# A change to a kernel

A Trainium2 kernel in raw Bass. Each change is traced through the code before it is run; then its result is given, and at the end why.

## The inputs

From the reference program:

~~~python
D_MODEL = 1024
BATCH = 1
SEQ = 1024
DEPTH = 2
GRID_W = 64
CTX_LEN = 256
RET_HEADS = 8
RET_DK = 64
RET_DV = 64
QK_WIDTH = RET_HEADS * RET_DK
RET_WIDTH = RET_HEADS * RET_DV
CONV_CH = 512
CONV_WIDTH = 31
MIX_WIDTH = RET_WIDTH + CONV_CH
D_FF = 4 * D_MODEL
CHUNK = 128
ROPE_BASE = 10000.0
LN_EPS = 1e-5
DEEPNORM_ALPHA = (2 * DEPTH) ** 0.25
DEEPNORM_BETA = (8 * DEPTH) ** -0.25
Q_OFF = 0
K_OFF = Q_OFF + QK_WIDTH
V_OFF = K_OFF + QK_WIDTH
G_OFF = V_OFF + RET_WIDTH
A_OFF = G_OFF + RET_WIDTH
B_OFF = A_OFF + CONV_CH
IN_WIDTH = B_OFF + CONV_CH
kernel_name = 'hybrid_retention_conformer_dit'
_drawn_inputs = setup_inputs
def setup_inputs(seed: int = 0) -> dict:
    key = jax.random.key(seed)
    ks = jax.random.split(key, 22)
    f32 = jnp.float32
    def nrm(k, shape, s):
        return jax.random.normal(k, shape, f32) * s
    base_rate = jnp.log(-jnp.log1p(-(2.0 ** (-5.0 - jnp.arange(RET_HEADS, dtype=f32)))))
    v_scale = jnp.ones((IN_WIDTH,), f32).at[V_OFF:G_OFF].set(DEEPNORM_BETA)
    return {
        'x': nrm(ks[0], (BATCH, SEQ, D_MODEL), 1.0),
        'c': nrm(ks[1], (BATCH, D_MODEL), 1.0),
        'ctx': nrm(ks[2], (BATCH, CTX_LEN, D_MODEL), 1.0),
        'c_ctx': nrm(ks[3], (D_MODEL,), 1.0),
        'w_ada': nrm(ks[4], (DEPTH, D_MODEL, 6 * D_MODEL), 0.5 * D_MODEL ** -0.5),
        'b_ada': nrm(ks[5], (DEPTH, 6 * D_MODEL), 0.01),
        'w_in': nrm(ks[6], (DEPTH, D_MODEL, IN_WIDTH), D_MODEL ** -0.5) * v_scale,
        'ret_log_rate_fwd': base_rate + nrm(ks[7], (DEPTH, RET_HEADS), 0.1),
        'ret_log_rate_bwd': base_rate + nrm(ks[8], (DEPTH, RET_HEADS), 0.1),
        'ret_gn_w': 1.0 + nrm(ks[9], (DEPTH, RET_WIDTH), 0.02),
        'ret_gn_b': nrm(ks[10], (DEPTH, RET_WIDTH), 0.02),
        'conv_w': nrm(ks[11], (DEPTH, CONV_WIDTH, CONV_CH), CONV_WIDTH ** -0.5),
        'conv_b': nrm(ks[12], (DEPTH, CONV_CH), 0.02),
        'conv_ln_w': 1.0 + nrm(ks[13], (DEPTH, CONV_CH), 0.02),
        'conv_ln_b': nrm(ks[14], (DEPTH, CONV_CH), 0.02),
        'w_out': nrm(ks[15], (DEPTH, MIX_WIDTH, D_MODEL), DEEPNORM_BETA * MIX_WIDTH ** -0.5),
        'ln1_w': 1.0 + nrm(ks[16], (DEPTH, D_MODEL), 0.02),
        'ln1_b': nrm(ks[17], (DEPTH, D_MODEL), 0.02),
        'w_ff1': nrm(ks[18], (DEPTH, D_MODEL, D_FF), D_MODEL ** -0.5),
        'w_ff2': nrm(ks[19], (DEPTH, D_FF, D_MODEL), DEEPNORM_BETA * D_FF ** -0.5),
        'ln2_w': 1.0 + nrm(ks[20], (DEPTH, D_MODEL), 0.02),
        'ln2_b': nrm(ks[21], (DEPTH, D_MODEL), 0.02),
    }
def setup_inputs(seed=0):
    import zlib
    import numpy as np
    out = dict(_drawn_inputs(seed))
    spreads = {}
    factors = {'b_ada': 6.312,
     'ret_log_rate_fwd': 22.648,
     'ret_log_rate_bwd': 22.712,
     'ret_gn_w': 41.925,
     'ret_gn_b': 41.938,
     'conv_b': 8.0,
     'conv_ln_w': 34.129,
     'conv_ln_b': 34.402}
    for name, (base, spread) in spreads.items():
        noise = np.random.default_rng([zlib.crc32(name.encode()), seed]).standard_normal(out[name].shape)
        drawn = base * np.exp(spread * noise) if base else spread * noise
        out[name] = jnp.asarray(drawn.astype(out[name].dtype))
    for name, factor in factors.items():
        out[name] = (out[name] * factor).astype(out[name].dtype)
    return out
~~~

## The kernel

This version passes the check below. Parts that the changes do not touch are left out, as marked.

~~~python
from contextlib import ExitStack
import numpy as np
import concourse.bass as bass
from concourse import mybir
from concourse.alu_op_type import AluOpType as ALU
F32 = mybir.dt.float32
F32R = mybir.dt.float32r
ACT = mybir.ActivationFunctionType
AX = mybir.AxisListType
P = 128
D = 1024
KT = D // P
DEPTH = 2
CTX_TILES, LAT_TILES = 2, 8
NT = CTX_TILES + LAT_TILES
NTOK = NT * P
HEADS, DK = 8, 64
# ... lines 18 to 20 left out
REACH = TAPS // 2
FF = 4 * D
# ... lines 23 to 27 left out
UNIT = 1024
BLK = 256
NBLK = FF // BLK
RING = 6
IN_UNITS, OUT_UNITS = 24, 8
LAYER_UNITS = IN_UNITS + OUT_UNITS + 4 * NBLK
UT = REACH + CTX_TILES * P + 2 * REACH + LAT_TILES * P + REACH
def tiles_of(layer):
    return list(range(0 if layer < DEPTH - 1 else CTX_TILES, NT))
def chunks_of(layer):
    lat = [(CTX_TILES, 4), (CTX_TILES + 4, 4)]
    return ([(0, CTX_TILES)] if layer < DEPTH - 1 else []) + lat
GROUPS = [("AB", 0), ("AB", 1), ("Q", 0), ("AB", 2), ("Q", 1), ("AB", 3), ("Q", 2), ("Q", 3)]
UNIT_OF = {group: sum(2 if kind == "AB" else 4 for kind, _ in GROUPS[:i]) for i, group in enumerate(GROUPS)}
PROJ_BANKS = 3
ADA_FIRST = 2
ADA_OWN = list(range(ADA_FIRST, 6))
# ... lines 45 to 49 left out
def mix_in_plan(layer):
    tiles = tiles_of(layer)
    runs = len(chunks_of(layer))
    steps = []
    for kind, i in GROUPS:
# ... lines 55 to 60 left out
        kind = group[0] if group[0] == "Q" else "BA"[u - UNIT_OF[group]]
        return max(n for n, st in enumerate(steps) if st[:2] == (kind, group[1]))
# ... lines 63 to 68 left out
    pieces = [(s, k) for s in (() if layer else ADA_OWN) for k in range(KT)]
    finished, stored, pause, consumed = [], [], 2, False
    while n < len(steps) or posts or len(valued) < PAIRS * len(tiles) or pieces or finished or stored:
# ... lines 72 to 90 left out
        else:
            following = [x for x in ready if x not in scored][:1]
# ... lines 93 to 98 left out
        while evacs and evacs[0] <= n:
            kind, p, t = steps[evacs[0]]
            if kind == "Q" and p and t in tiles and (p - 1, t) not in valued:
# ... lines 102 to 109 left out
        while posts and k < 2 and evac_at.get(posts[0], n) < n:
            kind, p, t = steps[posts[0]]
            plan.append(("post", posts.pop(0)))
            k += 1
            if t == NT - 1:
# ... lines 115 to 121 stand in the diff
            while b < len(chain) and room > 0:
                room -= P * chunks_of(layer)[chain[b][1]][1] // 2
                b += 1
            plan.append(("taps", ct, a, b))
# ... lines 126 to 144 left out
def shape_constants():
# ... lines 146 to 148 left out
    cols = np.stack([-(i + 1), -(P - i), -(P - 1 - i), -i], axis=1)
# ... lines 150 to 162 left out
    runs = len(chunks_of(l))
    conv_steps, q_tiles, ret_steps = 4 * runs, PAIRS * NT, PAIRS * n
    t_in, t_mlp = (1 + runs if l else runs) * KT, runs * KT
    hidden, shares = 2 * runs * NBLK, 2 * n * NBLK
# ... lines 167 to 176 left out
        small_in=96 if l else 32, mod2_in=64, conv_in=80, rope_in=32, rows_in=96, gate_in=64, gate2_in=32, ln2_in=32, cv_st=64,
# ... lines 178 to 193 left out
def build(nc, x, c, ctx, c_ctx, w_ada, b_ada, w_in, rate_f, rate_b, gn_w, gn_b, conv_w, conv_b,
          cln_w, cln_b, w_out, ln1_w, ln1_b, w_ff1, w_ff2, ln2_w, ln2_b, const_cols, const_rope, out):
    es = ExitStack()
    with es:
# ... lines 198 to 211 left out
        x_hi, x_lo = x_hl[:, 0], x_hl[:, 1]
# ... lines 213 to 216 left out
        raw = sb("raw", [P, 2, UNIT])
        KEEP, Y_SIZE = 656, 6400
        WORK = KEEP + NT * D + Y_SIZE
        work = sb("work", [P, WORK])
        def carver(at, limit):
            state = [at]
            def take(*shape):
                n = int(np.prod(shape))
                piece = work[:, state[0]:state[0] + n]
                state[0] += n
                assert state[0] <= limit, (state[0], limit)
                if len(shape) == 2:
                    piece = piece.rearrange("p (a b) -> p a b", b=shape[1])
                elif len(shape) == 3:
                    piece = piece.rearrange("p (a b c) -> p a b c", b=shape[1], c=shape[2])
                return piece
            return take
# ... lines 234 to 244 left out
        modc = keep(4, 2, KT)
# ... lines 246 to 252 left out
        XA = KEEP
        YA = XA + NT * D
        X = work[:, XA:YA].rearrange("p (t d) -> p t d", d=D)
# ... lines 256 to 271 left out
        q_diag = diag_both[:, 0:4 * P].rearrange("p (a b) -> p a b", a=2)
        s_diag = diag_both[:, 4 * P:].rearrange("p (a b) -> p a b", a=2)
        inter = m(2 * P)
        o_out = m(2, P)
# ... lines 276 to 282 stand in the diff
        g_in = y(2, 512)
        cv_in = y(2, 4, P)
        sq = y(512)
        z_t = y(512)
        ln1_rows = work[:, YA:YA + 2 * D].rearrange("p (a b) -> p a b", b=D)
        y = carver(YA, WORK)
# ... lines 289 to 293 left out
        ln2_rows = ada_whole
# ... lines 295 to 298 left out
        banks = [es.enter_context(nc.psum_tensor(f"bank{i}", [P, 512], F32)) for i in range(8)]
# ... lines 300 to 304 left out
        w_high, w_ready, w_used = sem("w_high"), sem("w_ready"), sem("w_used")
# ... lines 306 to 314 left out
        S = {name: sem(name) for name in counts}
# ... lines 316 to 323 left out
        BEFORE = [counted_before(l) for l in range(DEPTH)]
        PLANS = [mix_in_plan(l) for l in range(DEPTH)]
        def group_of_unit(u):
            return max((g for g in GROUPS if UNIT_OF[g] <= u), key=UNIT_OF.get)
        def unit_parts(l, u):
            if u < IN_UNITS:
                kind, i = group = group_of_unit(u)
                if kind == "AB":
                    at = (5, 4)[u - UNIT_OF[group]] * 512 + i * P
# ... lines 333 to 353 left out
        def fetch(act, parity, parts):
            for cols, src in parts:
                dst = raw[:, parity, cols]
                if len(src.shape) == 3:
                    dst = dst.rearrange("p (a b) -> p a b", b=src.shape[2])
                act.dma_start(dst, src).then_inc(raw_in[parity], 32 // len(parts))
        def slot(s, part):
# ... lines 361 to 370 stand in the diff
                kind, i = group = group_of_unit(u)
                part = u - UNIT_OF[group]
                if kind == "Q" and part < 3:
                    eng.wait_ge(w_used, 18 * l + 3 * i + part + 1)
                else:
                    last_use = ("Q" if kind == "Q" else "BA"[part], i)
                    eng.wait_ge(S["proj_done"], s0["proj_done"] + 1 + max(n for n, st in enumerate(PLANS[l][0]) if st[:2] == last_use))
            else:
                g, part = (u - IN_UNITS) // 4, u % 4
                if part < 3:
                    eng.wait_ge(w_used, 18 * l + 12 + 3 * g + part + 1)
                else:
                    eng.wait_ge(S["z_done"], s0["z_done"] + (g + 1) * len(tiles_of(l)))
# ... lines 384 to 390 stand in the diff
            else:
                unit_released(eng, l, {0: n_in - 6, 1: n_in - 5, 2: n_in - 2, 3: n_in - 1}[u - n_in])
        def split_high(act, l, u, following):
# ... lines 394 to 400 stand in the diff
                fetch(act, (un + 1) % 2, unit_parts(*following))
        def next_unit(l, u):
            if u + 1 < LAYER_UNITS:
                return (l, u + 1)
            return (l + 1, 0) if l + 1 < DEPTH else None
# ... lines 406 to 412 stand in the diff
            nc.tensor.matmul(out_ps, hi, wlo, start=False, stop=False)
            return nc.tensor.matmul(out_ps, lo, whi, start=False, stop=last)
        def project(pe, l, u0, t, out_ps, first_tile, last_tile, done, part=slice(0, 512)):
            cols = slice(t * P, (t + 1) * P)
            for k in range(KT):
                u = u0 + k // 2
# ... lines 419 to 432 stand in the diff
            order = (6, 2, 3, 4, 5) if 2 * len(tiles_of(l)) % 5 == 0 else (2, 3, 4, 5, 6, 7)
            return banks[order[i % len(order)]]
        def share_reuse(l, i):
            m = 2 * len(tiles_of(l))
# ... lines 437 to 442 stand in the diff
            T, k, turns = tiles_of(l), 0, []
            items = in_chunks(l, 1)
            for turn in range(len(T) + 2):
                turns.append([])
                room = 8 if turn <= len(T) else KT * CTX_TILES * 2
                while k < len(items) - KT and T.index(items[k][0] + items[k][1] - 1) + 4 <= turn and sum(items[i][1] for i in turns[-1]) < room:
# ... lines 449 to 456 left out
        def ada_products(pe, s, k, columns):
            for q in range(4):
                mm = nc.tensor.matmul(ada_bank(s)[32 * q:32 * q + 2, 0:2 * P], cond_s[:, k, :], columns(q), start=k == 0, stop=k == KT - 1)
            mm.then_inc(ada_used, 1)
        def cond_of(t):
            return 1 if t < CTX_TILES else 0
        def ln_source_ready(eng, l, which, t_last):
            if which:
                eng.wait_ge(S["ln1_done"], BEFORE[l]["ln1_done"] + tiles_of(l).index(t_last) + 1)
            elif l:
                eng.wait_ge(S["ln2_done"], BEFORE[l - 1]["ln2_done"] + tiles_of(l - 1).index(t_last) + 1)
            else:
                eng.wait_ge(x_in[[CTX_TILES - 1, CTX_TILES + 3, NT - 1].index(t_last)], 16)
        def conv_ranges(l):
            lat = 2 * REACH + CTX_TILES * P
            runs = [(CTX_TILES * P, 512, lat), (CTX_TILES * P + 512, 512, lat + 512)]
# ... lines 473 to 639 left out
        def _(pe):
# ... lines 641 to 645 left out
            for s in range(ADA_FIRST):
                pe.wait_ge(ada_row, s + 1)
                for b in range(2):
                    mm = nc.tensor.transpose(banks[s][:, b * P:(b + 1) * P], ada_b[s][:, b * P:(b + 1) * P], ident)
                mm.then_inc(mod_turned, 1)
            def transpose_step(l, which, j):
                s0, base = BEFORE[l], N_IN0 * which
                t0, n, k = in_chunks(l, which)[j]
# ... lines 654 to 658 left out
                for i in range(n):
                    mm = nc.tensor.transpose(tr_bank(which, j)[:, i * P:(i + 1) * P], X[:, t0 + i, k * P:(k + 1) * P], ident)
                mm.then_inc(S["tr_in"], 1)
            for l in range(DEPTH):
                s0, T = BEFORE[l], tiles_of(l)
                n = len(T)
                steps, plan = PLANS[l]
                qn, bs, as_ = ([sum(st[0] == kind for st in steps[:i]) for i in range(len(steps) + 1)] for kind in "QBA")
                def project_step(i):
                    kind, p, t = steps[i]
                    out_ps = ps_proj[i % PROJ_BANKS]
                    if kind == "Q":
                        project(pe, l, UNIT_OF["Q", p], t, out_ps[:, :], t == 0, t == NT - 1, S["proj_done"],
                                slice(0, 512) if has_query(l, t) else slice(P, 3 * P))
# ... lines 673 to 685 stand in the diff
                        mm = nc.tensor.matmul(o, slot(s, 1)[:, wc], x_hi[:, k, cols], start=False, stop=k == KT - 1)
# ... lines 687 to 697 stand in the diff
                for a in plan:
                    if a[0] == "proj":
                        i = a[1]
                        if i < PROJ_BANKS:
                            continue
                        j = i - PROJ_BANKS
# ... lines 704 to 748 left out
                for st in range(n + 3):
                    if st < n:
# ... lines 751 to 753 left out
                        elif st == 0:
# ... lines 755 to 759 left out
                            pe.wait_ge(S["conv_op"], s0["conv_op"] + 4 * TAPS * len(chunks))
                        for ct in range(4):
                            mm = nc.tensor.transpose(ps_c[st % 2][:, ct * P:(ct + 1) * P], cv_in[:, st % 2, ct, :], ident)
                        mm.then_inc(S["cvt_done"], 1)
# ... lines 764 to 770 left out
                    if 0 <= j < n:
# ... lines 772 to 775 left out
                        for k in range(KT):
                            mm = nc.tensor.transpose(ps_m[k // 4][:, (k % 4) * P:(k % 4 + 1) * P], X[:, T[j], k * P:(k + 1) * P], ident)
                        mm.then_inc(S["mixtr_done"], 1)
                for j, steps_now in enumerate(beside_ln1(l)):
                    if j < n:
                        pe.wait_ge(S["z_read"], s0["z_read"] + n + j - 1)
                        project(pe, l, IN_UNITS + 4, T[j], ps_z[j % 2][:, :], j == 0, j == n - 1, S["z_done"])
                    for i in steps_now:
                        transpose_step(l, 1, i)
# ... lines 785 to 793 stand in the diff
                        if j >= 2 or not first:
                            pe.wait_ge(S["relu_done"], s0["relu_done"] + b * HB + (j - 1))
                        cols = slice(t0 * P, (t0 + nt) * P)
                        for k in range(KT):
                            wc = slice(k * P, (k + 1) * P)
# ... lines 799 to 810 stand in the diff
                            yi = 2 * ti + half
                            if yi == 0:
                                pe.wait_ge(w_ready, b * 4 + (u0 + 4))
                            for ci, (t0, _) in enumerate(chunks):
                                if t == t0 and half == 0:
                                    pe.wait_ge(S["h_split"], s0["h_split"] + b * HB + 2 * (ci + 1))
                            if yi >= share_reuse(l, yi) or not first:
                                pe.wait_ge(S["y_read"], s0["y_read"] + b * YB + (yi - share_reuse(l, yi) + 1))
                            for f in range(2):
# ... lines 820 to 826 stand in the diff
                        for i in range(KT * ci, KT * (ci + 1)):
                            transpose_step(l, 1, i)
                    hidden(0, ci, True)
                def ada_visit(s, k):
# ... lines 831 to 836 left out
                if l == 0:
                    with pe.Fori(0, 6) as s:
                        for half in range(2):
                            b = s * 2 + (half + 1)
                            for ci in range(len(chunks)):
                                hidden(b, ci, False)
# ... lines 843 to 852 stand in the diff
            act.wait_ge(cond_in, 32)
            nc.scalar.activation(cond_s, cond, ACT.Silu).then_inc(cond_ready, 1)
            def normalise(l, ln, j):
                t = tiles_of(l)[j]
                act.wait_ge(S[ln + "_shift"], BEFORE[l][ln + "_shift"] + j + 1)
                nc.scalar.activation(X[:, t, :], X[:, t, :], ACT.Identity, bias=shift[:, j % 2, :], scale=rs[:, j % 2, :]).then_inc(S[ln + "_act"], 1)
            def load(l, u):
                split_high(act, l, u, next_unit(l, u))
            def ada_piece_load(s, k):
                l, j = s // 6, s % 6
                for half in range(2):
                    at = j * D + half * 512
                    act.dma_start(ada_half[half], w_ada[l, k * P:(k + 1) * P, at:at + 512]).then_inc(piece_in, 16)
            def modulate_step(l, which, j):
                s0, base = BEFORE[l], N_IN0 * which
                t0, n, k = in_chunks(l, which)[j]
                act.wait_ge(S["tr_in"], s0["tr_in"] + base + j + 1)
# ... lines 870 to 876 stand in the diff
                n = len(T)
                if l == 0:
                    for u in range(2):
                        load(l, u)
                act.wait_ge(S["one_added"], s0["one_added"] + 1)
# ... lines 882 to 889 stand in the diff
                act.wait_ge(S["split_in"], s0["split_in"] + N_IN0)
                steps, plan = PLANS[l]
                qn, bs, as_ = ([sum(st[0] == kind for st in steps[:i]) for i in range(len(steps) + 1)] for kind in "QBA")
# ... lines 893 to 896 left out
                for a in plan:
# ... lines 898 to 903 left out
                    elif a[0] == "masks":
                        act.wait_ge(S["small_in"], s0["small_in"] + (96 if l else 32))
# ... lines 906 to 912 left out
                        for h in range(2):
                            rows64 = slice(h * DK, (h + 1) * DK)
                            last = nc.scalar.activation(c_dec[rows64, :, :], decay[rows64, :, h::2], ACT.Exp, scale=-float(P))
# ... lines 916 to 979 left out
                for st in range(n + 2):
# ... lines 981 to 991 left out
                    if 0 <= j < n:
                        act.wait_ge(S["mixtr_done"], s0["mixtr_done"] + j + 1)
                        for half in range(2):
                            dst = x_hi[:, 4 * half:4 * half + 4, T[j] * P:(T[j] + 1) * P]
                            last = nc.scalar.activation(dst, banks[half][:, :].rearrange("p (a b) -> p a b", b=P), ACT.Copy)
                        last.then_inc(S["mix_hi"], 1)
                    if st < n:
                        act.wait_ge(S["conv_aff"], s0["conv_aff"] + st + 1)
                        nc.scalar.activation(X[:, T[st], 512:D], X[:, T[st], 512:D], ACT.Silu).then_inc(S["mix_b"], 1)
# ... lines 1001 to 1006 left out
                act.wait_ge(S["one_added"], s0["one_added"] + 2)
# ... lines 1008 to 1012 left out
                chunks = chunks_of(l)
                HB, YB = 2 * len(chunks), 2 * n
                u0 = l * LAYER_UNITS + IN_UNITS + OUT_UNITS
                def hidden(b, j, first=False):
                    nt = chunks[j // 2][1]
                    act.wait_ge(S["h_done"], s0["h_done"] + b * HB + (j + 1))
                    if j >= 2 or not first:
                        act.wait_ge(S["h_split"], s0["h_split"] + b * HB + (j - 1))
                    nc.scalar.activation(relu[:, j % 2, 0:nt * P], banks[j % 2][:, 0:nt * P], ACT.Relu).then_inc(S["relu_done"], 1)
                def next_weights(b, next_fetches):
                    for sl, following in enumerate(next_fetches):
                        if sl == 2:
# ... lines 1025 to 1031 stand in the diff
                def rest_of(b):
                    return [mlp_unit_parts(l, b, place) for place in (1, 2, 3)]
                for ci, (t0, nt) in enumerate(chunks):
                    if ci == 0:
                        load(l, IN_UNITS + OUT_UNITS + 2)
                    if ci == len(chunks) - 1:
# ... lines 1038 to 1042 left out
                    act.wait_ge(S["tr_in"], s0["tr_in"] + N_IN0 + KT * (ci + 1))
                    for t in range(t0, t0 + nt):
                        nc.scalar.activation(X[:, t, :], X[:, t, :], ACT.Copy, scale=ALPHA).then_inc(S["scaled"], 1)
                next_weights(0, [*rest_of(1), mlp_unit_parts(l, 2, 0)])
                with act.Fori(1, NBLK - 2) as b:
                    for j in range(HB):
                        hidden(b, j)
                    next_weights(b, [*rest_of(b + 1), mlp_unit_parts(l, b + 2, 0)])
                more = l + 1 < DEPTH
# ... lines 1052 to 1061 stand in the diff
            nc.gpsimd.memset(ada_b[1], 0.0)
            nc.gpsimd.memset(neg_half, -0.5).then_inc(half_set, 1)
            pool.wait_ge(half_set, 1)
# ... lines 1065 to 1071 stand in the diff
                    pool.wait_ge(x_st, 32)
                nc.gpsimd.memset(diag_both, 0.0).then_inc(S["zero_set"], 1)
                steps, plan = PLANS[l]
                q = 0
                for a in plan:
                    if a[0] == "load":
# ... lines 1078 to 1111 left out
                for st in range(n + 1):
                    if st < n:
# ... lines 1114 to 1123 left out
                        nc.gpsimd.tensor_tensor(o, o, rows[:, 1, :], ALU.add).then_inc(S["gn_aff"], 1)
# ... lines 1125 to 1131 left out
                def layer_norm_part(ln, done, ln_rows):
                    for st in range(n + 2):
                        if st < n:
                            pool.wait_ge(S[ln + "_var"], s0[ln + "_var"] + st + 1)
                            if st >= 2:
                                pool.wait_ge(S[ln + "_act"], s0[ln + "_act"] + st - 1)
                            nc.gpsimd.tensor_tensor(rs[:, st % 2, :], mv[:, st % 2, 1:2], neg_half[:, 0:1], ALU.pow).then_inc(S[ln + "_pow"], 1)
                        if st >= 2:
                            j = st - 2
                            xt = X[:, T[j], :]
                            if by_vector(ln, j):
                                pool.wait_ge(S[ln + "_x"], s0[ln + "_x"] + sum(by_vector(ln, i) for i in range(j + 1)))
                            else:
                                pool.wait_ge(S[ln + "_act"], s0[ln + "_act"] + j + 1)
# ... lines 1146 to 1151 stand in the diff
                    split_low(pool, l, IN_UNITS + OUT_UNITS + u)
                u0 = l * LAYER_UNITS + IN_UNITS + OUT_UNITS
                def mlp_block(b, units):
# ... lines 1155 to 1161 stand in the diff
                layer_norm_part("ln2", S["ln2_done"], ln2_rows)
        @block.vector
        def _(dve):
            chained = [0]
# ... lines 1166 to 1169 left out
            def ada_bias(s):
                dve.wait_ge(ada_used, KT * (s + 1))
                dve.wait_ge(bias_in, 64 * max(s + 1, ADA_FIRST))
                for q in range(4):
                    row = ada_bias_rows(s, q)
                    last = nc.vector.tensor_tensor(row, ada_bank(s)[32 * q:32 * q + 2, 0:2 * P], row, ALU.add)
                last.then_inc(ada_row, 1)
            for s in range(ADA_FIRST):
                ada_bias(s)
            def split_step(l, which, j):
# ... lines 1180 to 1186 stand in the diff
                nc.vector.tensor_tensor(x_lo[:, k, cols], m32, x_hi[:, k, cols].bitcast(F32), ALU.subtract).then_inc(S["split_in"], 1)
            def row_stats(par, t, done):
                for half in range(2):
                    nc.vector.bn_stats(bn[:, par, 6 * half:6 * half + 6], X[:, t, half * 512:(half + 1) * 512]).then_inc(dve_chain, 1)
                chained[0] += 2
                dve.wait_ge(dve_chain, chained[0])
                link(nc.vector.bn_aggr(mv[:, par, :], bn[:, par, :]))
                nc.vector.tensor_scalar(mv[:, par, 1:2], mv[:, par, 1:2], EPS, None, ALU.add).then_inc(done, 1)
            def ln_shift(l, j, ln):
                dve.wait_ge(S[ln + "_pow"], BEFORE[l][ln + "_pow"] + j + 1)
                nc.vector.scalar_tensor_tensor(shift[:, j % 2, :], mv[:, j % 2, 0:1], -1.0, rs[:, j % 2, :], ALU.mult, ALU.mult).then_inc(S[ln + "_shift"], 1)
            def ln_weight(l, j, ln, ln_rows):
                if by_vector(ln, j):
                    dve.wait_ge(S[ln + "_act"], BEFORE[l][ln + "_act"] + j + 1)
                    xt = X[:, tiles_of(l)[j], :]
                    nc.vector.tensor_tensor(xt, xt, ln_rows[:, 0, :], ALU.mult).then_inc(S[ln + "_x"], 1)
# ... lines 1203 to 1211 stand in the diff
                    columns = modc[:, s, :, :].rearrange("p c (q b) -> p c q b", b=2)
                    last = nc.vector.tensor_scalar(columns, turned, float(s), None, ALU.add)
                if l == 0:
                    last.then_inc(S["one_added"], 1)
                for j in range(N_IN0):
# ... lines 1217 to 1223 left out
                steps, plan = PLANS[l]
                qn, bs, as_ = ([sum(st[0] == kind for st in steps[:i]) for i in range(len(steps) + 1)] for kind in "QBA")
                runs = conv_ranges(l)
# ... lines 1227 to 1229 left out
                for a in plan:
                    if a[0] == "evac" and steps[a[1]][0] == "A":
                        i = a[1]
                        _, ct, r = steps[i]
                        t0, nt = chunks_of(l)[r]
# ... lines 1235 to 1238 left out
                        at = REACH + t0 * P + (2 * REACH if t0 >= CTX_TILES else 0)
# ... lines 1240 to 1315 left out
                for st in range(n + 3):
# ... lines 1317 to 1350 left out
                    if 0 <= j < n:
                        dve.wait_ge(S["mix_hi"], s0["mix_hi"] + j + 1)
                        cols = slice(T[j] * P, (T[j] + 1) * P)
                        for half in range(2):
                            last = nc.vector.tensor_tensor(x_lo[:, 4 * half:4 * half + 4, cols], banks[half][:, :].rearrange("p (a b) -> p a b", b=P),
# ... lines 1356 to 1359 left out
                nc.vector.tensor_scalar(modc[:, 3, :, :], modc[:, 3, :, :], 1.0, None, ALU.add).then_inc(S["one_added"], 1)
                for st, steps_now in enumerate(beside_ln1(l)):
                    if st < n:
                        dve.wait_ge(S["z_done"], s0["z_done"] + n + st + 1)
                        nc.vector.tensor_tensor(z_t, banks[2 + st % 2][:, :], g_in[:, cond_of(T[st]), :], ALU.mult).then_inc(S["z_read"], 1)
# ... lines 1365 to 1373 left out
                chunks = chunks_of(l)
                HB, YB = 2 * len(chunks), 2 * n
                def hidden(b, j, first):
                    t0, nt = chunks[j // 2]
                    cols = slice(t0 * P, (t0 + nt) * P)
                    w = nt * P
                    a32 = relu[:, j % 2, 0:w]
                    dve.wait_ge(S["relu_done"], s0["relu_done"] + b * HB + (j + 1))
                    nc.vector.tensor_tensor(a32, a32, a32, ALU.mult).then_inc(S["h_sq"], 1)
                    dve.wait_ge(S["h_sq"], s0["h_sq"] + b * HB + (j + 1))
                    if j == 0 and not first:
                        dve.wait_ge(S["y_done"], s0["y_done"] + b * YB)
# ... lines 1386 to 1393 stand in the diff
                            dve.wait_ge(S["scaled"], s0["scaled"] + ti + 1)
                        for half in range(2):
                            yi = 2 * ti + half
                            hc = slice(half * 512, (half + 1) * 512)
                            dve.wait_ge(S["y_done"], s0["y_done"] + b * YB + (yi + 1))
                            if yi >= 2 or not first:
                                dve.wait_ge(S["y_add"], s0["y_add"] + b * YB + (yi - 1))
# ... lines 1401 to 1415 stand in the diff
                            split_step(l, 1, i)
                    hidden(0, 2 * ci, True)
                    hidden(0, 2 * ci + 1, True)
                share(0, True)
                if l == 0:
                    with dve.Fori(0, 6) as s:
# ... lines 1422 to 1428 left out
                        for q in range(4):
                            row = ada_bias_rows(ADA_FIRST, q)
                            last = nc.vector.tensor_tensor(row, ps_ada[32 * q:32 * q + 2, 0:2 * P], row, ALU.add)
                        last.then_inc(ada_row, 1)
                with dve.Fori(1 if l else 13, NBLK - 1) as b:
# ... lines 1434 to 1445 stand in the diff
def kernel(**inputs):
    import concourse.bacc as bacc
    from concourse.bass_utils import run_bass_kernel_spmd
    nc = bacc.Bacc("TRN2", target_bir_lowering=False, num_devices=1)
# ... lines 1450 to 1456 left out
~~~

## The check

Each version is built for the chip and then run in the instruction-level simulator with its race detector on. The run must end, and the outputs must be finite and agree with the reference within bounds. A version can fail by a data race, a semaphore race, a deadlock, NaN or inf, wrong values, a read of memory that it has not written, or a refusal by the build. The simulator fills memory that was never written with NaN and refuses most reads of bytes that still belong to an earlier tile.

## Change 1, to the kernel above

~~~diff
--- before.py
+++ after.py
@@ -115,7 +115,8 @@
                 plan.append(("scan", p))
                 assert not p or all((p - 1, u) in valued for u in tiles)
                 ready += [(p, u) for u in tiles]
-        room = 1536 if runs < 3 else 1920 if n >= len(steps) or steps[n][0] != "Q" else 1280
+        width = 4 * P if n >= len(steps) or steps[n][0] == "Q" else chunks_of(layer)[steps[n][2]][1] * P
+        room = 3 * width
         while taps and room > 0:
             ct, a = taps.pop(0)
             b = a
@@ -276,7 +277,7 @@
         sig = m(512)
         dist = inter.rearrange("p (a b) -> p a b", b=P)
         ident_s = o_out[:, 0, :]
-        mod32 = carver(YA + 4096, WORK)(2, 512)
+        mod32 = [carver(YA + at, WORK)(2, 512) for at in (1024, 4096)]
         y = carver(YA, WORK)
         rows = y(4, 512)
         gate_row = y(2, 512)
@@ -361,10 +362,12 @@
             if s < 4:
                 return (w_hi, w_lo)[part][:, s, :]
             return (h_hi, h_lo)[part][:, :, :].rearrange("p a b -> p (a b)")[:, (s - 4) * UNIT:(s - 3) * UNIT]
-        def mlp_slot(place):
-            return (place + 2) % 4
-        def slot_of(u):
-            return u % RING if u < IN_UNITS + OUT_UNITS else mlp_slot(u - IN_UNITS - OUT_UNITS)
+        def mlp_slot(l, place):
+            return place if l else (place + 2) % 4
+        def slot_of(l, u):
+            if u < IN_UNITS + OUT_UNITS:
+                return (2, 3, 0, 1, 4, 5)[u % RING] if l else u % RING
+            return mlp_slot(l, u - IN_UNITS - OUT_UNITS)
         def unit_released(eng, l, u):
             s0 = BEFORE[l]
             if u < IN_UNITS:
@@ -384,7 +387,9 @@
         def slot_free(eng, l, u):
             n_in = IN_UNITS + OUT_UNITS
             if u < RING:
-                if l:
+                if l and u < 2:
+                    eng.wait_ge(S["h_done"], BEFORE[l]["h_done"])
+                elif l:
                     eng.wait_ge(S["y_done"], BEFORE[l - 1]["y_done"] + 2 * len(tiles_of(l - 1)) * NBLK)
             elif u < n_in:
                 unit_released(eng, l, u - RING)
@@ -394,7 +399,7 @@
             un = l * LAYER_UNITS + u
             act.wait_ge(raw_in[un % 2], 32 * (un // 2 + 1))
             slot_free(act, l, u)
-            nc.scalar.activation(slot(slot_of(u), 0), raw[:, un % 2, :], ACT.Copy).then_inc(w_high, 1)
+            nc.scalar.activation(slot(slot_of(l, u), 0), raw[:, un % 2, :], ACT.Copy).then_inc(w_high, 1)
             if following is not None:
                 if un:
                     act.wait_ge(w_ready, un)
@@ -406,7 +411,7 @@
         def split_low(pool, l, u):
             un = l * LAYER_UNITS + u
             pool.wait_ge(w_high, un + 1)
-            s = slot_of(u)
+            s = slot_of(l, u)
             nc.gpsimd.tensor_tensor(slot(s, 1), raw[:, un % 2, :], slot(s, 0).bitcast(F32), ALU.subtract).then_inc(w_ready, 1)
         def three_passes(out_ps, hi, lo, whi, wlo, first, last):
             nc.tensor.matmul(out_ps, hi, whi, start=first, stop=False)
@@ -419,14 +424,16 @@
                 if first_tile and k % 2 == 0:
                     pe.wait_ge(w_ready, l * LAYER_UNITS + u + 1)
                 wc = slice((k % 2) * 512 + part.start, (k % 2) * 512 + part.stop)
-                s = slot_of(u)
+                s = slot_of(l, u)
                 mm = three_passes(out_ps[:, part], x_hi[:, k, cols], x_lo[:, k, cols], slot(s, 0)[:, wc], slot(s, 1)[:, wc],
                                   k == 0, k == KT - 1)
                 if last_tile and k in (1, 3, 5):
                     mm.then_inc(w_used, 1)
             mm.then_inc(done, 1)
         def in_chunks(l, which):
-            chunks = [(0, CTX_TILES)] + chunks_of(DEPTH - 1) if which == 0 else chunks_of(l)
+            chunks = chunks_of(l)
+            if l and which == 0:
+                chunks = chunks + [(0, CTX_TILES)]
             return [(t0, n, k) for t0, n in chunks for k in range(KT)]
         N_IN0 = len(in_chunks(0, 0))
         def share_bank(l, i):
@@ -437,6 +444,14 @@
             return next(k for k in range(1, m + 1) if share_bank(l, (i - k) % m) is share_bank(l, i))
         def tr_bank(which, j):
             return banks[((4, 5, 3, 6, 7), (6, 7, 4, 5))[which][j % (4 if which else 5)]]
+        def last_block(l):
+            chunks, T = chunks_of(l), tiles_of(l)
+            seq = [("hidden", 0), ("hidden", 1)]
+            for ci, (t0, nt) in enumerate(chunks):
+                shares = [("share", T.index(t)) for t in range(t0, t0 + nt)]
+                following = [("hidden", 2 * ci + 2 + f) for f in range(2) if ci + 1 < len(chunks)]
+                seq += following[:1] + shares[:2] + following[1:] + shares[2:]
+            return seq
         def by_vector(ln, j):
             return j % 2 == 1
         def beside_ln1(l):
@@ -673,13 +688,12 @@
                         return
                     u = UNIT_OF["AB", p] + "BA".index(kind)
                     t0, nt = chunks_of(l)[t]
-                    s, cols = slot_of(u), slice(t0 * P, (t0 + nt) * P)
+                    s, cols = slot_of(l, u), slice(t0 * P, (t0 + nt) * P)
                     if t == 0:
                         pe.wait_ge(w_ready, l * LAYER_UNITS + u + 1)
                     for k in range(KT):
                         if kind == "B" and p == 0:
-                            chunk = t + (1 if l else 0)
-                            pe.wait_ge(S["split_in"], s0["split_in"] + KT * chunk + k + 1)
+                            pe.wait_ge(S["split_in"], s0["split_in"] + KT * t + k + 1)
                         wc, o = slice(k * P, (k + 1) * P), out_ps[:, 0:nt * P]
                         nc.tensor.matmul(o, slot(s, 0)[:, wc], x_hi[:, k, cols], start=k == 0, stop=False)
                         nc.tensor.matmul(o, slot(s, 0)[:, wc], x_lo[:, k, cols], start=False, stop=False)
@@ -687,11 +701,12 @@
                     mm.then_inc(S["proj_done"], 1)
                 if l:
                     pe.wait_ge(S["y_read"], s0["y_read"])
-                for j in range(2 * KT):
+                ahead = KT if l else 2 * KT
+                for j in range(ahead):
                     transpose_step(l, 0, j)
                 for i in range(PROJ_BANKS):
                     project_step(i)
-                    for j in range(2 * KT + 4 * i, min(2 * KT + 4 * i + 4, N_IN0)):
+                    for j in range(ahead + 4 * i, min(ahead + 4 * i + 4, N_IN0) if i < PROJ_BANKS - 1 else N_IN0):
                         transpose_step(l, 0, j)
                 pe.wait_ge(S["split_in"], s0["split_in"] + N_IN0)
                 pe.wait_ge(S["zero_set"], s0["zero_set"] + 1)
@@ -785,9 +800,9 @@
                 chunks = chunks_of(l)
                 HB, YB = 2 * len(chunks), 2 * n
                 u0 = l * LAYER_UNITS + IN_UNITS + OUT_UNITS
-                def hidden(b, ci, first):
+                def hidden(b, ci, first, halves=(0, 1)):
                     t0, nt = chunks[ci]
-                    for f in range(2):
+                    for f in halves:
                         j = 2 * ci + f
                         if ci == 0:
                             pe.wait_ge(w_ready, b * 4 + (u0 + f + 1))
@@ -799,12 +814,13 @@
                             o = banks[j % 2][:, 0:nt * P]
                             if first and f == 0:
                                 pe.wait_ge(S["split_in"], s0["split_in"] + N_IN0 + KT * ci + k + 1)
-                            nc.tensor.matmul(o, slot(mlp_slot(f), 0)[:, wc], x_hi[:, k, cols], start=k == 0, stop=False)
-                            nc.tensor.matmul(o, slot(mlp_slot(f), 0)[:, wc], x_lo[:, k, cols], start=False, stop=False)
-                            mm = nc.tensor.matmul(o, slot(mlp_slot(f), 1)[:, wc], x_hi[:, k, cols], start=False, stop=k == KT - 1)
+                            nc.tensor.matmul(o, slot(mlp_slot(l, f), 0)[:, wc], x_hi[:, k, cols], start=k == 0, stop=False)
+                            nc.tensor.matmul(o, slot(mlp_slot(l, f), 0)[:, wc], x_lo[:, k, cols], start=False, stop=False)
+                            mm = nc.tensor.matmul(o, slot(mlp_slot(l, f), 1)[:, wc], x_hi[:, k, cols], start=False, stop=k == KT - 1)
                         mm.then_inc(S["h_done"], 1)
-                def share(b, first, pieces=None):
-                    for ti, t in enumerate(T):
+                def share(b, first, pieces=None, tiles=range(n)):
+                    for ti in tiles:
+                        t = T[ti]
                         if pieces and ti == n // 2:
                             ada_visit(*pieces)
                         for half in range(2):
@@ -820,7 +836,7 @@
                                 wc = slice(half * 512, (half + 1) * 512)
                                 cols = slice(t * P, (t + 1) * P)
                                 mm = three_passes(share_bank(l, yi)[:, :], h_hi[:, f, cols], h_lo[:, f, cols],
-                                                  slot(mlp_slot(2 + f), 0)[:, wc], slot(mlp_slot(2 + f), 1)[:, wc], f == 0, f == 1)
+                                                  slot(mlp_slot(l, 2 + f), 0)[:, wc], slot(mlp_slot(l, 2 + f), 1)[:, wc], f == 0, f == 1)
                             mm.then_inc(S["y_done"], 1)
                 for ci in range(len(chunks)):
                     if ci == len(chunks) - 1:
@@ -843,10 +859,15 @@
                                 if ci == 1:
                                     ada_visit(s, 4 * half)
                             share(b, False, (s, 4 * half + 2))
-                with pe.Fori(1 if l else 13, NBLK) as b:
+                with pe.Fori(1 if l else 13, NBLK - 1) as b:
                     for ci in range(len(chunks)):
                         hidden(b, ci, False)
                     share(b, False)
+                for kind, i in last_block(l):
+                    if kind == "hidden":
+                        hidden(NBLK - 1, i // 2, False, [i % 2])
+                    else:
+                        share(NBLK - 1, False, None, [i])
         @block.scalar
         def _(act):
             fetch(act, 0, unit_parts(0, 0))
@@ -870,7 +891,7 @@
                 if j >= 2:
                     act.wait_ge(S["split_in"], s0["split_in"] + base + j - 1)
                 cd = cond_of(t0)
-                nc.scalar.activation(mod32[:, j % 2, 0:n * P], tr_bank(which, j)[:, 0:n * P], ACT.Identity,
+                nc.scalar.activation(mod32[which][:, j % 2, 0:n * P], tr_bank(which, j)[:, 0:n * P], ACT.Identity,
                                      bias=modc[:, 2 * which, cd, k:k + 1], scale=modc[:, 2 * which + 1, cd, k:k + 1]).then_inc(S["mod_in"], 1)
             for l in range(DEPTH):
                 s0, T = BEFORE[l], tiles_of(l)
@@ -882,8 +903,8 @@
                 for j in range(N_IN0):
                     if l == 0 and j in (KT, KT + 4):
                         load(l, 2 + (j > KT))
-                    if l and j % 5 == 0 and j < 20:
-                        load(l, j // 5)
+                    if l and j in (4, 12):
+                        load(l, 2 + (j > 4))
                     modulate_step(l, 0, j)
                 if l:
                     act.wait_ge(x_st, 32)
@@ -1025,7 +1046,7 @@
                             act.wait_ge(S["y_done"], s0["y_done"] + b * YB + YB)
                         un = u0 + 4 + sl
                         act.wait_ge(raw_in[un % 2], b * 64 + 32 * (un // 2 + 1))
-                        nc.scalar.activation(slot(mlp_slot(sl), 0), raw[:, un % 2, :], ACT.Copy).then_inc(w_high, 1)
+                        nc.scalar.activation(slot(mlp_slot(l, sl), 0), raw[:, un % 2, :], ACT.Copy).then_inc(w_high, 1)
                         if following is not None:
                             act.wait_ge(w_ready, b * 4 + un)
                             fetch(act, (un + 1) % 2, following)
@@ -1052,10 +1073,14 @@
                 for j in range(HB):
                     hidden(NBLK - 2, j)
                 next_weights(NBLK - 2, [*rest_of(NBLK - 1), unit_parts(l + 1, 0) if more else None])
-                for j in range(HB):
-                    hidden(NBLK - 1, j)
-                for j in range(n):
-                    normalise(l, "ln2", j)
+                seq = last_block(l)
+                for p in range(len(seq) + 1):
+                    if p < len(seq) and seq[p][0] == "hidden":
+                        hidden(NBLK - 1, seq[p][1])
+                    if p and seq[p - 1][0] == "share":
+                        normalise(l, "ln2", seq[p - 1][1])
+                    if more and p - seq.index(("hidden", HB - 1)) in (0, 2):
+                        load(l + 1, (p - seq.index(("hidden", HB - 1))) // 2)
         @block.gpsimd
         def _(pool):
             nc.gpsimd.memset(ada_b[0], 0.0)
@@ -1065,7 +1090,7 @@
             for l in range(DEPTH):
                 s0, T = BEFORE[l], tiles_of(l)
                 n = len(T)
-                for u in range(4):
+                for u in range(2 if l else 0, 4):
                     split_low(pool, l, u)
                 pool.wait_ge(S["split_in"], s0["split_in"] + N_IN0)
                 if l:
@@ -1146,6 +1171,8 @@
                                 nc.gpsimd.tensor_tensor(xt, xt, ln_rows[:, 0, :], ALU.mult).then_inc(S[ln + "_own"], 1)
                                 pool.wait_ge(S[ln + "_own"], s0[ln + "_own"] + j // 2 + 1)
                             nc.gpsimd.tensor_tensor(xt, xt, ln_rows[:, 1, :], ALU.add).then_inc(done, 1)
+                        if ln == "ln2" and l + 1 < DEPTH and st in (7, 9):
+                            split_low(pool, l + 1, (st - 7) // 2)
                 pool.wait_ge(S["gate_in"], s0["gate_in"] + 64)
                 layer_norm_part("ln", S["ln1_done"], ln1_rows)
                 for u in (2, 3):
@@ -1155,7 +1182,7 @@
                     for sl in range(units):
                         un = u0 + 4 + sl
                         pool.wait_ge(w_high, b * 4 + (un + 1))
-                        nc.gpsimd.tensor_tensor(slot(mlp_slot(sl), 1), raw[:, un % 2, :], slot(mlp_slot(sl), 0).bitcast(F32), ALU.subtract).then_inc(w_ready, 1)
+                        nc.gpsimd.tensor_tensor(slot(mlp_slot(l, sl), 1), raw[:, un % 2, :], slot(mlp_slot(l, sl), 0).bitcast(F32), ALU.subtract).then_inc(w_ready, 1)
                 with pool.Fori(0, NBLK - 1) as b:
                     mlp_block(b, 4)
                 pool.wait_ge(S["ln2_in"], s0["ln2_in"] + 32)
@@ -1180,7 +1207,7 @@
                 s0, base = BEFORE[l], N_IN0 * which
                 t0, n, k = in_chunks(l, which)[j]
                 cols = slice(t0 * P, (t0 + n) * P)
-                m32 = mod32[:, j % 2, 0:n * P]
+                m32 = mod32[which][:, j % 2, 0:n * P]
                 dve.wait_ge(S["mod_in"], s0["mod_in"] + base + j + 1)
                 nc.vector.tensor_copy(x_hi[:, k, cols], m32).then_inc(S["hi_in"], 1)
                 dve.wait_ge(S["hi_in"], s0["hi_in"] + base + j + 1)
@@ -1203,9 +1230,6 @@
             for l in range(DEPTH):
                 s0, T = BEFORE[l], tiles_of(l)
                 n = len(T)
-                if l:
-                    dve.wait_ge(S["small_in"], s0["small_in"] + 96)
-                    nc.vector.tensor_scalar(modc[:, 1, :, :], modc[:, 1, :, :], 1.0, None, ALU.add).then_inc(S["one_added"], 1)
                 for s in range(0 if l else ADA_FIRST):
                     dve.wait_ge(mod_turned, s + 1)
                     turned = banks[s][:, 0:2 * P].rearrange("p (b q r) -> p b q r", b=2, r=32)[:, :, :, 0:2].rearrange("p b q c -> p c q b")
@@ -1386,8 +1410,9 @@
                     nc.vector.tensor_copy(h_hi[:, j % 2, cols], a32).then_inc(S["h_high"], 1)
                     dve.wait_ge(S["h_high"], s0["h_high"] + b * HB + (j + 1))
                     nc.vector.tensor_tensor(h_lo[:, j % 2, cols], a32, h_hi[:, j % 2, cols].bitcast(F32), ALU.subtract).then_inc(S["h_split"], 1)
-                def share(b, first, last=False):
-                    for ti, t in enumerate(T):
+                def share(b, first, tiles=range(n)):
+                    for ti in tiles:
+                        t = T[ti]
                         if first:
                             if ti == 0:
                                 dve.wait_ge(S["gate2_in"], s0["gate2_in"] + 32)
@@ -1401,15 +1426,6 @@
                             nc.vector.tensor_tensor(y_t[:, yi % 2, :], share_bank(l, yi)[:, :], gate2[:, cond_of(t), hc], ALU.mult).then_inc(S["y_read"], 1)
                             dve.wait_ge(S["y_read"], s0["y_read"] + b * YB + (yi + 1))
                             nc.vector.tensor_tensor(X[:, t, hc], X[:, t, hc], y_t[:, yi % 2, :], ALU.add).then_inc(S["y_add"], 1)
-                        if last:
-                            dve.wait_ge(S["y_add"], s0["y_add"] + b * YB + 2 * (ti + 1))
-                            row_stats(ti % 2, t, S["ln2_var"])
-                            if ti >= 1:
-                                ln_shift(l, ti - 1, "ln2")
-                            if ti == 2:
-                                dve.wait_ge(S["ln2_in"], s0["ln2_in"] + 32)
-                            if ti >= 2:
-                                ln_weight(l, ti - 2, "ln2", ln2_rows)
                 for ci in range(len(chunks)):
                     if ci == len(chunks) - 1:
                         for i in range(KT * ci, KT * (ci + 1)):
@@ -1434,12 +1450,24 @@
                     for j in range(HB):
                         hidden(b, j, False)
                     share(b, False)
-                for j in range(HB):
-                    hidden(NBLK - 1, j, False)
-                share(NBLK - 1, False, last=True)
-                ln_shift(l, n - 1, "ln2")
-                ln_weight(l, n - 2, "ln2", ln2_rows)
-                ln_weight(l, n - 1, "ln2", ln2_rows)
+                if l + 1 < DEPTH:
+                    s1 = BEFORE[l + 1]
+                    dve.wait_ge(S["small_in"], s1["small_in"] + 96)
+                    nc.vector.tensor_scalar(modc[:, 1, :, :], modc[:, 1, :, :], 1.0, None, ALU.add).then_inc(S["one_added"], 1)
+                dve.wait_ge(S["ln2_in"], s0["ln2_in"] + 32)
+                seq = last_block(l)
+                for p in range(len(seq) + 2):
+                    if p < len(seq) and seq[p][0] == "hidden":
+                        hidden(NBLK - 1, seq[p][1], False)
+                    elif p < len(seq):
+                        ti = seq[p][1]
+                        share(NBLK - 1, False, [ti])
+                        dve.wait_ge(S["y_add"], s0["y_add"] + (NBLK - 1) * YB + 2 * (ti + 1))
+                        row_stats(ti % 2, T[ti], S["ln2_var"])
+                    if 0 < p <= len(seq) and seq[p - 1][0] == "share":
+                        ln_shift(l, seq[p - 1][1], "ln2")
+                    if p > 1 and seq[p - 2][0] == "share":
+                        ln_weight(l, seq[p - 2][1], "ln2", ln2_rows)
 INPUTS = ["x", "c", "ctx", "c_ctx", "w_ada", "b_ada", "w_in", "ret_log_rate_fwd", "ret_log_rate_bwd",
           "ret_gn_w", "ret_gn_b", "conv_w", "conv_b", "conv_ln_w", "conv_ln_b", "w_out", "ln1_w", "ln1_b",
           "w_ff1", "w_ff2", "ln2_w", "ln2_b"]
~~~

### Trace

1. Hunks in order.
 - `room` for conv taps is recomputed in the plan.
 - `mod32` becomes two buffers, at YA+1024 and YA+4096.
 - `mlp_slot` and `slot_of` depend on the layer, with callers to match.
 - `slot_free` for layer 1, u<2, waits on `h_done`.
 - `in_chunks(1,0)` puts the context chunk last, and `last_block` is new.
 - PE: the `split_in` index, `ahead`, `halves`, `tiles`, and the last block following `last_block`.
 - ACT: `mod32[which]`, the layer 1 loads at j=4 and j=12, and a last block that mixes relu, `normalise` and `load(l + 1, ...)`.
 - Pool: layer 1 units 0 and 1 are split inside the ln2 loop at st 7 and 9.
 - DVE: `one_added` for layer 1 moves ahead of layer 0's last block, which follows `last_block` too.

2. Plan `room`: 3*width is 768 or 1536 elements. It only spreads taps over plan entries, and every engine reads the same plan. The code that drains leftover taps is partly left out, so nothing is claimed beyond that.

3. Slots. Do the reuse tables still match? In layer 1, units 26, 27, 30, 31 have u%6 = 2, 3, 0, 1, mapped to slots 0, 1, 2, 3. `unit_released` pairs places 0..3 with exactly those units, and `mlp_slot(1, place)` is 0..3. In layer 0 they give 2, 3, 0, 1, equal to (place+2)%4. Units (1,0) and (1,1) take slots 2 and 3, which hold places 0 and 1 of layer 0, read on PE only by `hidden`. The wait on all `h_done` covers them.

4. `in_chunks`. Layer 0 keeps (0,2),(2,4),(6,4). Layer 1 is (2,4),(6,4),(0,2). B of run t waits for KT*t+k+1. With `ahead`=8, step 0 needs 8 splits. Four transposes follow steps 0 and 1, so 16 are issued before step 2. If step 1 were B of run 1, it would need 16 with 12 issued. The step-building lines are left out. The old code had 20 issued at that point against a need of 24, so in a passing version B of run 1 cannot have been step 1. This closes.

5. `mod32[0]` at YA+1024: could it overwrite a buffer still in use by the tail of layer 0, such as `y_t`? Its exact address is left out. ACT reaches `modulate_step(1, 0, 0)` only after its last `normalise`, which waits on `ln2_shift`. DVE posts that after its wait on `y_add`, so even the last `y_t` read is ordered. Other neighbours are in left-out lines.

6. `last_block(0)`, by hand, with n=10 and HB=6: index 0 h0, 1 h1, 2 h2, 3 s0, 4 s1, 5 h3, 6 h4, 7 s2, 8 s3, 9 h5, 10 s4, 11 s5, 12 s6, 13 s7, 14 s8, 15 s9. Shares are ascending, so the counted waits on `y_done`, `ln2_var` and `ln2_done` keep their meaning. Chunk 1's `h_split` of 4 is met, since h3 precedes s2 on PE and DVE.

7. Does DVE against ACT lock in the middle? At p=5 ACT does relu h3, then normalise 1. DVE does hidden 3, then `ln_shift` 1. Relu h3 needs PE's h3, issued after s1, whose banks DVE frees at p=4. No cycle here.

8. ACT's loads. `p - seq.index(("hidden", HB - 1)) in (0, 2)` with index 9 gives p=9 for `load(1, 0)` and p=11 for `load(1, 1)`. At p=9, ACT does relu h5, then normalise 3, then `split_high` with un=96. It writes slot 2 and fetches unit (1,1) after `act.wait_ge(w_ready, un)`, that is 96. Layer 0 has 32+64=96 units, and the last is split by `mlp_block` at b=14, so 96 arrives.

9. At p=11: seq[11] is s5, so there is no relu. seq[10] is s4, so `normalise(l, "ln2", 4)` brings `ln2_act` to 5. Then comes `load(1, 1)` with un=97. `next_unit(1, 1)` is (1,2), not None, so after the high part ACT executes `act.wait_ge(w_ready, un)` with 97. Which instruction makes the 97th increment? Only `split_low(pool, 1, 0)`, now placed by `if ln == "ln2" and l + 1 < DEPTH and st in (7, 9)` at st=7; the early one is gone, as the layer 1 loop starts at 2.

10. What does Pool need to reach the end of st=7? In that trip `pool.wait_ge(S[ln + "_var"], s0[ln + "_var"] + st + 1)` asks for 8. Then `pool.wait_ge(S[ln + "_act"], s0[ln + "_act"] + st - 1)` asks for `ln2_act` 6. The same trip's j=5 is by DVE, and its `ln2_x` in turn waits `ln2_act` of 6. So Pool needs six normalises before `split_low`, while ACT has done five (j=0..4).

11. Could ACT issue normalise 5 sooner? It sits at p=12, after p=11's load in program order, and a wait in ACT's stream holds what follows; the Trainium skill gives ScalarE a strict FIFO queue. Could Pool run `split_low` sooner? It comes last in the st=7 body. At st=6 Pool asks for act 5, which is met, so it enters st=7 and stops. So ACT waits for `w_ready` 97, and Pool waits for `ln2_act` 6, which only ACT can post. This is a cycle on every schedule.

12. Recheck of the off-by-one in step 9: normalise runs on `seq[p - 1]`, so j=4 at p=11 is the fifth, counting j=0 at p=4, 1 at p=5, 2 at p=8, 3 at p=9. The count stands. DVE would also stall, at p=13 in `ln_weight(5)`, and PE follows on `y_read`.

13. The remaining places. DVE's early waits on `small_in` and `ln2_in` depend on DMA issuers in left-out lines. The `one_added` order stays 1, 2, 3. The `modc[:, 1]` update precedes its layer 1 reader through `one_added`.

14. Weighing. Slots, chunk order and share order hold together. The first thing met is the cycle between ACT's second prefetch in layer 0's last block and Pool's ln2 trip 7, independent of timing and needing no unseen line. No earlier race shows in the printed lines. The forecast is a deadlock.

Verdict before the run: it deadlocks (chance of passing: 3 in 100).

### Result

The version deadlocked.

~~~text
DeadlockException: Deadlock detected!
simulate(): machine quiescent with 9 timeline(s) still parked — deadlock:
  Core 0: ACT waits for PL, PL waits for ACT.
  The program has branches, so an instruction said to be still to come may never run.
  Core 0: ACT is stuck at I-10967 (DMACopy, kernel.py:360): w_ready (Sem103) is 96 and must be >= 97. PL I-13164 (TensorTensor, kernel.py:415) would add 1, but comes 2 instructions after I-13160, where PL is stuck; 39 more instructions would add to it.
  Core 0: PL is stuck at I-13160 (TensorTensor, kernel.py:1163): ln2_act (Sem161) is 5 and must be >= 6. ACT I-10969 (Activation, kernel.py:879) would add 1, but comes 1 instruction after I-10967, where ACT is stuck; 12 more instructions would add to it.
  Core 0: DVE is stuck at I-17079 (TensorTensor, kernel.py:1229): ln2_act (Sem161) is 5 and must be >= 6. ACT I-10969 (Activation, kernel.py:879) would add 1, but comes 1 instruction after I-10967, where ACT is stuck; 12 more instructions would add to it.
  Core 0: PE is stuck at I-5929 (EventSemaphore, just before kernel.py:675): y_read (Sem211) is 316 and must be >= 320. DVE I-17082 (TensorTensor, kernel.py:1426) would add 1, but comes 2 instructions after I-17079, where DVE is stuck; 51 more instructions would add to it.
  Core 0: SP is stuck at I-551 (DMACopy, kernel.py:545): ln2_done (Sem162) is 5 a
~~~

## Trying a fix

Steps 9 to 11 found it: ACT's `w_ready` 96 against 97 is `load(1, 1)` at p=11; Pool's `ln2_act` 5 against 6 is trip 7, ahead of `split_low`. DVE and PE follow. The load must come after the sixth normalise, so p=12; the other loads have no such cycle.

~~~diff
--- before.py
+++ after.py
@@ -1080,5 +1080,5 @@
                     if p and seq[p - 1][0] == "share":
                         normalise(l, "ln2", seq[p - 1][1])
-                    if more and p - seq.index(("hidden", HB - 1)) in (0, 2):
+                    if more and p - seq.index(("hidden", HB - 1)) in (0, 3):
                         load(l + 1, (p - seq.index(("hidden", HB - 1))) // 2)
         @block.gpsimd
~~~

At p=12 ACT first normalises j=5, so `ln2_act` is 6 before the wait for 97. DVE then posts `ln2_var` 8 at p=13 and `ln2_x` 3 after it, and Pool reaches `split_low`. Three halved rounds down to 1, so unit and counts stay; trip 9 finds `w_high` 98. The risk is a hidden second fault: `mod32[0]` or the early layer 1 steps may meet left-out lines. The cycle itself looks closed. Chance of passing: 73 in 100.

The patched version passed the check.

The pass confirms that the second load clears the cycle once it follows the sixth normalise; on a chip the patched version was not run. The patch cures the fault and keeps both prefetches in layer 0's last block. ACT now holds normalise 6 until trip 7's split, which needs share 7's `ln2_var`. By the printed code, moving that split to trip 6 would also break this cycle, since that trip asks for `ln2_act` 5; it was not run.

## Why change 1 failed

The deciding rule is the one of step 11: a wait holds whatever its engine's stream has queued behind it, and the Trainium skill's strict FIFO for ScalarE leaves no way round. Before the change, ACT finished all of layer 0's normalises before layer 1's first load, and Pool split units 0 and 1 after its whole ln2 loop, so neither wait could hold the other. The semaphore cycle is in the program itself, so a chip would hang too; not run.

The trace in hindsight. The forecast was right, by the right cause. Steps 9 to 11 decided it, and they hold.

Step 12's recount (fifth normalise at p=11) and its stall at p=13 in `ln_weight(5)` are borne out by the DVE entry. In the last block DVE had made 16 of 20 `y_read` increments, which are shares 0 to 7, and PE's 320 is layer 1's entry wait on `y_read`.

Steps 2, 4, 5 and 13 leaned partly on left-out lines: leftover taps, the step order, neighbours of `mod32`, and the DMAs behind `small_in` and `ln2_in`. The deadlock came before layer 1's projections and did not test them, though DVE had by then passed its waits on `small_in` and `ln2_in`. The patched version, which differs only in where the second load sits, passed, so those doubts did not fail the check there.

To carry over. When a prefetch is interleaved into a pipelined loop on one engine and its partner step into another engine's loop, count at the prefetch's wait how many loop items its own engine has finished, and compare that with how many the partner's trip demands before it reaches the releasing increment.
